# A change to a kernel

A Trainium2 kernel in raw Bass. Each change is traced through the code before it is run; then its result is given, and at the end why.

## The inputs

From the reference program:

~~~python
D_MODEL = 1024
BATCH = 1
SEQ = 512
DEPTH = 1
PLE_DIM = 256
M_HEADS = 4
M_HEAD_DIM = 128
M_WIDTH = M_HEADS * M_HEAD_DIM
M_CONV = 4
M_CHUNK = 64
DA_HEADS = 4
DA_HEAD_DIM = 64
DA_V_DIM = 2 * DA_HEAD_DIM
DA_QK_WIDTH = DA_HEADS * 2 * DA_HEAD_DIM
DA_WIDTH = DA_HEADS * DA_V_DIM
Q_BLOCK = 128
REL_BUCKETS = 32
REL_MAX_DIST = 128
D_FF = 2816
FFN_CONV = 3
N_BRANCHES = 2
EPS = 1e-6
NEG_BIG = -1e30
SPLITS = (M_WIDTH, M_WIDTH, M_WIDTH, M_WIDTH, M_HEADS, M_HEADS,
          DA_QK_WIDTH, DA_QK_WIDTH, DA_WIDTH, N_BRANCHES * D_MODEL)
IN_COLS = sum(SPLITS)
_first_inputs = first_inputs
DEPTH_2 = 2
N_MIXERS = 3
BLOCK = 128
NORM_EPS = 1e-6
SB_HEADS = 16
SB_HEAD_DIM = 64
SB_WIDTH = SB_HEADS * SB_HEAD_DIM
MLA_HEADS = 8
MLA_NOPE_DIM = 128
MLA_ROPE_DIM = 64
MLA_QK_DIM = MLA_NOPE_DIM + MLA_ROPE_DIM
MLA_V_DIM = 128
MLA_Q_RANK = 256
MLA_KV_RANK = 128
MLA_WIDTH = MLA_HEADS * MLA_V_DIM
ROPE_THETA = 10000.0
SWA_HEADS = 16
SWA_KV_HEADS = 4
SWA_HEAD_DIM = 64
H_A = 8
def setup_inputs(seed=0):
    out = dict(first_inputs(seed))
    for name, value in second_inputs(seed + 1).items():
        if name != "x":
            out[name + "_2"] = value
    for name, value in third_inputs(seed + 2).items():
        if name != "x":
            out[name + "_3"] = value
    return out
def setup_inputs(seed=0):
    import zlib
    import numpy as np
    out = dict(_drawn_inputs(seed))
    spreads = {}
    factors = {'m_conv_b': 7.518,
     'norm_ple_g': 8.0,
     'l0_norm_2': 8.0,
     'l1_norm_2': 8.0,
     'l1_q_a_norm_2': 8.0,
     'l1_kv_a_norm_2': 8.0,
     'l1_q_head_norm_2': 8.0,
     'l1_k_head_norm_2': 8.0,
     'norm_post_g_3': 23.424,
     'b_ada_3': 8.0,
     'norm_pre_g_3': 8.0,
     'sgu_ln_g_3': 6.527,
     'sgu_ln_b_3': 6.444,
     'sgu_b_3': 6.519,
     'fox_b_f_3': 3.939,
     'gnorm_a_g_3': 5.737,
     'gnorm_b_g_3': 5.94}
    for name, (base, spread) in spreads.items():
        noise = np.random.default_rng([zlib.crc32(name.encode()), seed]).standard_normal(out[name].shape)
        drawn = base * np.exp(spread * noise) if base else spread * noise
        out[name] = __import__('jax').numpy.asarray(drawn.astype(out[name].dtype))
    for name, factor in factors.items():
        out[name] = (out[name] * factor).astype(out[name].dtype)
    return out
~~~

## The kernel

This version passes the check below. Parts that the changes do not touch are left out, as marked.

~~~python
from contextlib import ExitStack
import numpy as np
import concourse.bass as bass
from concourse import mybir
F32 = mybir.dt.float32
F32R = mybir.dt.float32r
ALU = mybir.AluOpType
ACT = mybir.ActivationFunctionType
AX = mybir.AxisListType
P = 128
S = 512
D = 1024
DT = D // P
NQ = S // P
# ... lines 15 to 17 left out
CH = FT // 2
# ... lines 19 to 22 left out
SB_HEADS, SB_D = 16, 64
SB_PAIRS = SB_HEADS // 2
# ... lines 25 to 31 left out
BLK = [S - P * i for i in range(NQ)]
OFF = [0, 512, 896, 1152]
ZOFF = [0, 512, 1024, 896]
STRIPS = sum(BLK)
# ... lines 36 to 56 left out
G_SBV = G_PGATE + 4
G_SBG, G_SBQK, G_OUT2 = G_SBV + 4, G_SBV + 8, G_SBV + 16
# ... lines 59 to 66 left out
def build(nc, x_in, p_in, par_in, con_in, hot_in, rows_in, sguw_in, w_in, ada_in, rel_tmp, out, stage):
    with ExitStack() as ctx:
# ... lines 69 to 71 left out
        def sem(name):
            if name not in sems:
                sems[name] = ctx.enter_context(nc.semaphore(name))
            return sems[name]
        X = sb("X", [P, DT, S])
        HH = sb("HH", [P, DT, S], F32R)
        HL = sb("HL", [P, DT, S], F32R)
        YH = sb("YH", [P, DT, S], F32R)
        YL = sb("YL", [P, DT, S], F32R)
# ... lines 81 to 86 left out
        LBH = sb("LBH", [P, STRIPS], F32R)
        LBL = sb("LBL", [P, STRIPS], F32R)
# ... lines 89 to 91 left out
        PS = ctx.enter_context(nc.psum_tensor("PS", [P, 8, S], F32))
        PSF = PS[:, :, :].rearrange("p b n -> p (b n)")
# ... lines 94 to 101 left out
        class Carve:
# ... lines 103 to 109 left out
            def tiles(self, k, n=S):
                return self(k * n).rearrange("p (k n) -> p k n", k=k)
        a = Carve(ARENA_N - 9 * S)
        NT, NRS = a.tiles(8), a(S)
        a = Carve()
        VM, OG, QB, KB = a.tiles(NQ, M_W), a.tiles(4), a.tiles(2), a.tiles(2)
        AMB, ARG, CQ, HB = a(STRIPS), a(STRIPS), a.tiles(2), a.tiles(2)
# ... lines 117 to 119 left out
        VD, BT, QB_, KB_ = a.tiles(NQ, DA_W), a.tiles(4), a.tiles(2), a.tiles(2)
        SS, AJ, AT, HB_ = a.tiles(4), a.tiles(2), a.tiles(2), a.tiles(2)
        SQB_, RSB_, TB_, HOT = a(S), a(S), a(S), a(2 * NREL)
        a = Carve()
        GS, MIX, MT = a.tiles(4), a.tiles(8), a.tiles(2)
        a = Carve()
        CV, GE, GT = a.tiles(4), a.tiles(2), a.tiles(2)
        ada_at = a.at
        ADA = [a(2048) for _ in range(3)]
        PIN = a.tiles(2)
        ACC = ARENA[:, ada_at:ada_at + DT * S].rearrange("p (k n) -> p k n", k=DT)
        a = Carve()
        PPR, PSG = a.tiles(8), a.tiles(2)
        a = Carve()
        SV, SG, SQ_, SK_ = a.tiles(NQ, D), a.tiles(8), a.tiles(2), a.tiles(2)
        AZ, LB, ST = [a(STRIPS) for _ in range(2)], [a(STRIPS) for _ in range(2)], a(S)
        a = Carve()
        LV, LG, SQR = a.tiles(NQ, D), a.tiles(8), a.tiles(4)
        RAW = QKT0 = a.tiles(4)
        QKT = [QKT0, a.tiles(4)]
        RK, KBASE = a(S), a(S)
        PB, PT = a.tiles(2), a.tiles(2)
# ... lines 142 to 144 left out
        UG, VGT, FV = a.tiles(4), a.tiles(NQ, 512), a.tiles(NQ, 512)
        LNB, SGW, SGB = a.tiles(2), a(1024).rearrange("p (h i) -> p h i", h=8), a(512).rearrange("p (q i) -> p q i", q=4)
        YA, YB = a.tiles(4), a.tiles(4)
        FQ, FK = a.tiles(2), a.tiles(2)
        PB_, PT_ = a.tiles(2), a.tiles(2)
# ... lines 150 to 153 left out
        def psb(b, rows=slice(0, P)):
            return PS[rows, b, :]
# ... lines 156 to 207 left out
        def _(pool):
            def low(g, s):
                pool.wait_ge(sem("w_hi"), g + 1)
                nc.gpsimd.tensor_tensor(WL[s][:, :], WT[s][:, :], WH[s][:, :].bitcast(F32),
                                        ALU.subtract).then_inc(sem("w_lo"), 1)
# ... lines 213 to 219 left out
        def _(pe):
            n = dict(phase=0, sq=0, h=0, pending=False)
            tiles = [0]
# ... lines 223 to 226 left out
            def open_panel(g):
                pe.wait_ge(sem("w_lo"), g + 1)
                return g
            def take():
                t = tiles[0]
                tiles[0] += 1
                b = t % 2
                if t >= 2:
                    pe.wait_ge(sem(f"a_free{b}"), t // 2)
                return b
            def exact3(o, w, r, first, last):
                i0 = nc.tensor.matmul(o, w[0], r[0], start=first, stop=False, skip_group_check=True)
                nc.tensor.matmul(o, w[0], r[1], start=False, stop=False, skip_group_check=True)
                i2 = nc.tensor.matmul(o, w[1], r[0], start=False, stop=last, skip_group_check=True)
                return i0, i2
            def wtile(s, kt, ncol, k, c0, c1, base=0):
                w = lambda t: t[s][:, base + k * ncol + c0:base + k * ncol + c1]
                return w(WH), w(WL)
            def used(g, i0):
                if not (isinstance(g, int) and g == 0):
                    i0.then_inc(sem("w_used"), 1)
            def feature_tiles(g, s, kt, ncol, rh, rl, cols, base=0, first_of_panel=True, bank=None, done="a_done"):
                for j, c in enumerate(cols):
                    b = take() if bank is None else bank(j)
                    for k in range(kt):
                        if kt == DT:
                            h_tile(k)
                        i0, i2 = exact3(psb(b), wtile(s, kt, ncol, k, c, c + P, base), (rh(k), rl(k)), k == 0, k == kt - 1)
                        if first_of_panel and j == 0 and k == 0:
                            used(g, i0)
                    i2.then_inc(sem(done), 1)
            def token_tiles(g, s, kt, ncol, width, nt):
                per = S // width
                for t0 in range(0, NQ, per):
                    for c in range(0, ncol, width):
                        b = take()
                        for q in range(per):
                            tok = slice(P * (t0 + q), P * (t0 + q + 1))
                            for k in range(kt):
                                h_tile(k)
                                i0, i2 = exact3(PS[:, b, q * width:(q + 1) * width], (nt[0][:, k, tok], nt[1][:, k, tok]),
                                                wtile(s, kt, ncol, k, c, c + width), k == 0, k == kt - 1)
                                if t0 == 0 and c == 0 and q == 0 and k == 0:
                                    used(g, i0)
                        i2.then_inc(sem("a_done"), 1)
            h_hi, h_lo = (lambda k: HH[:, k, :]), (lambda k: HL[:, k, :])
# ... lines 273 to 290 left out
            def panel_h(g):
                open_panel(g)
                feature_tiles(g, g % 2, 8, 256, h_hi, h_lo, (0, P))
            def v_panel(g):
                open_panel(g)
                token_tiles(g, g % 2, 8, 256, 256, (HH, HL))
            def out_gemm(g0, ready=True):
                for g in range(g0, g0 + 4):
                    open_panel(g)
                    feature_tiles(g, g % 2, 8, 256, y_hi, y_lo, (0, P))
# ... lines 301 to 306 left out
            open_panel(G_IF)
            feature_tiles(G_IF, G_IF % 2, 8, P, h_hi, h_lo, (0,))
            for g in (G_VM, G_VM + 1):
                v_panel(g)
            for g in (G_OG, G_OG + 1):
                panel_h(g)
# ... lines 313 to 317 left out
            panel_h(G_MQK)
            pe.wait_ge(sem("u_ready"), 2)
            for h in range(M_HEADS):
# ... lines 321 to 329 left out
                for i in range(NQ + 1):
                    if i == 2:
                        if h < M_HEADS - 1:
                            panel_h(G_MQK + h + 1)
# ... lines 334 to 363 left out
            panel_h(G_DQK)
            pe.wait_ge(sem("relrow_ready"), 1)
            for h in range(DA_HEADS):
                pe.wait_ge(sem("dqk_ready"), 2 * (h + 1))
                for step in range(NQ + 2):
                    if step == 1:
                        if h < DA_HEADS - 1:
                            panel_h(G_DQK + h + 1)
# ... lines 372 to 408 left out
            for jp in range(4):
                for q in range(2):
                    panel_h(G_MERGE + 3 * jp + q)
                g = open_panel(G_MERGE + 3 * jp + 2)
                ym = lambda k, o=0: YH[:, k + o, :]
                for j in range(2):
                    for br in range(2):
                        feature_tiles(g, g % 2, 4, 256, lambda k: YH[:, 4 * br + k, :], lambda k: YL[:, 4 * br + k, :],
# ... lines 417 to 420 left out
            def ffn(g0, ada_on):
                t0 = tiles[0]
                def up(c, par_g):
                    for q in range(4):
                        g = g0 + (3 * c - 1 if not (isinstance(c, int) and c == 0) else 0) + q // 2
                        s = (par_g + q // 2) % 2
                        if q % 2 == 0:
                            open_panel(g)
# ... lines 429 to 432 left out
                        for k in range(8):
                            h_tile(k)
                            i0, i2 = exact3(psb(b), wtile(s, 8, 256, k, P * (q % 2), P * (q % 2) + P), (h_hi(k), h_lo(k)), k == 0, k == 7)
                            if q % 2 == 0 and k == 0:
                                used(g, i0)
                        i2.then_inc(sem("a_done"), 1)
                down0 = n.get("down", 0)
                b0 = (8 * CH + 4) * (down0 // CH)
                def down(c, s, last=False):
                    g = g0 + 3 * c + 4 - (2 if last else 0)
                    open_panel(g)
                    pe.wait_ge(sem("g_ready"), down0 + c + 1)
                    for j in range(8):
                        b = 4 + j % 4
                        pe.wait_ge(sem("b_read"), b0 + 8 * c + j + 1)
                        for k in range(2):
                            i0, i2 = exact3(psb(b), wtile(s, 2, D, k, P * j, P * j + P), (YH[:, k, :], YL[:, k, :]), k == 0, k == 1)
                            if j == 0 and k == 0:
                                used(g, i0)
                        i2.then_inc(sem("b_done"), 1)
# ... lines 453 to 476 left out
                tiles[0] = t0 + 4 * CH
# ... lines 478 to 482 left out
            open_panel(G_PLE)
            feature_tiles(G_PLE, G_PLE % 2, 2, D, lambda k: YH[:, 2 + k, :], lambda k: YL[:, 2 + k, :], [P * j for j in range(8)])
            norm()
            for g in range(G_PGATE, G_PGATE + 4):
                panel_h(g)
                if g > G_PGATE:
                    square(2 * (g - G_PGATE) - 2)
                    square(2 * (g - G_PGATE) - 1)
            norm(first=6, ready=False)
            if stage == 2:
                return
            norm()
            for g in range(G_SBV, G_SBV + 4):
                v_panel(g)
            for g in range(G_SBG, G_SBG + 4):
                panel_h(g)
            panel_h(G_SBQK)
            pe.wait_ge(sem("conr_ready"), 1)
            for p in range(SB_PAIRS):
                pe.wait_ge(sem("sqk_ready"), 2 * (p + 1))
                if p:
                    pe.wait_ge(sem("so_read"), 2 * p)
                for i in (0, 1, 3, 2):
                    for e in range(2):
                        b0, r = 2 + 3 * e, slice(64 * e, 64 * e + 64)
                        z = PSF[:, S * b0 + ZOFF[i]:S * b0 + ZOFF[i] + BLK[i]]
                        nc.tensor.matmul(z, SK_[r, p % 2, P * i:P * (i + 1)], SQ_[r, p % 2, P * i:S], start=i != 3, stop=False,
                                         skip_group_check=True)
                for e in range(2):
                    for i in range(NQ):
                        o = S * (2 + 3 * e) + ZOFF[i]
# ... lines 514 to 531 stand in the diff
                        w = 2 * p + e
                        m = nc.tensor.matmul(PS[64 * e:64 * e + 64, 2 + 3 * e, P * i:S], SV[:, i, 64 * w:64 * w + 64],
                                             AZ[e][:, ZOFF[i]:ZOFF[i] + BLK[i]], start=i == 0, stop=i == NQ - 1, skip_group_check=True)
                        if i == NQ - 1:
                            m.then_inc(sem("so_ready"), 1)
            pe.wait_ge(sem("sy_ready"), SB_PAIRS)
            end_phase()
            out_gemm(G_OUT2)
            if stage == 3:
                return
            def attention(w, score, pb, pt, vcols, out_ap, out_free, meanwhile=None):
                for step in range(NQ + 2):
                    if step == 2 and meanwhile:
                        meanwhile()
                    if step < NQ:
                        v = NQ * w + step
                        if v >= 2:
                            pe.wait_ge(sem("pe_exp"), n["att"] + v - 1)
                        score(step, PS[:, 2 + step % 2, 0:P * (step + 1)]).then_inc(sem("s_ready"), 1)
                    if 1 <= step <= NQ:
                        j = step - 1
                        v = NQ * w + j
                        pe.wait_ge(sem("pn_ready"), n["att"] + v + 1)
                        if v >= 2:
                            pe.wait_ge(sem("pt_ready"), n["att"] + v - 1)
                        for kb in range(j + 1):
                            m = nc.tensor.transpose(PS[:, 4 + j % 2, P * kb:P * (kb + 1)], pb[:, j % 2, P * kb:P * (kb + 1)], IDENT)
                        m.then_inc(sem("ptr_ready"), 1)
                    if step >= 2:
# ... lines 561 to 569 left out
            open_panel(G_LAT)
            feature_tiles(G_LAT, G_LAT % 2, 8, 256, h_hi, h_lo, (0, P))
            open_panel(G_LAT + 1)
            feature_tiles(G_LAT + 1, (G_LAT + 1) % 2, 8, 256, h_hi, h_lo, (0, P))
            for g in range(G_MLG, G_MLG + 4):
                panel_h(g)
            for k0, k1 in ((0, 2), (2, 3)):
                b = take()
# ... lines 578 to 580 left out
                m.then_inc(sem("a_done"), 1)
            pe.wait_ge(sem("lat_ready"), 1)
            open_panel(G_MLV)
            s = G_MLV % 2
            for t in range(NQ):
                for c in range(2):
                    b = take()
                    i0, i2 = exact3(psb(b), (HH[:, 2, P * t:P * (t + 1)], HL[:, 2, P * t:P * (t + 1)]),
                                    (WH[s][:, S * c:S * (c + 1)], WL[s][:, S * c:S * (c + 1)]), True, True)
                    if t == 0 and c == 0:
                        used(G_MLV, i0)
                    i2.then_inc(sem("a_done"), 1)
            def mla_head(h):
                g = open_panel(G_MLH + h)
                s = g % 2
                feature_tiles(g, s, 2, 256, h_hi, h_lo, (0, P))
                feature_tiles(g, s, 1, P, lambda k: HH[:, 2, :], lambda k: HL[:, 2, :], (0,), base=512, first_of_panel=False)
                pe.wait_ge(sem("hsq_ready"), 3 * (h + 1))
                b = take()
                nc.tensor.matmul(psb(b), ONES, SQR[:, 2, :], start=True, stop=False)
                nc.tensor.matmul(psb(b), ONES[0:64, :], SQR[0:64, 3, :], start=False, stop=True).then_inc(sem("a_done"), 1)
                b = take()
# ... lines 603 to 606 left out
                m.then_inc(sem("a_done"), 1)
# ... lines 608 to 632 left out
            for g in (G_U, G_U + 1):
                panel_h(g)
            for g in (G_VG, G_VG + 1, G_FV, G_FV + 1):
                v_panel(g)
            open_panel(G_FF)
            feature_tiles(G_FF, G_FF % 2, 8, P, h_hi, h_lo, (0,))
            pe.wait_ge(sem("ln_ready"), NQ)
            pe.wait_ge(sem("sgw_ready"), 1)
            for q in range(4):
                b = take()
# ... lines 643 to 647 left out
                m.then_inc(sem("a_done"), 1)
            panel_h(G_FQK)
            pe.wait_ge(sem("ncum_ready"), 1)
            for p in range(FOX_HEADS // 2):
                pe.wait_ge(sem("fqk_ready"), 2 * (p + 1))
                for e in range(2):
# ... lines 654 to 663 left out
                    attention(w, score, PB_, PT_, lambda kb: FV[:, kb, 64 * w:64 * w + 64],
                              lambda j: PS[64 * e:64 * e + 64, 6 + p % 2, P * j:P * (j + 1)], out_free,
                              meanwhile=(lambda: panel_h(G_FQK + p + 1)) if e == 0 and p < FOX_HEADS // 2 - 1 else None)
            for q in range(2):
                b = take()
# ... lines 669 to 671 left out
                m.then_inc(sem("a_done"), 1)
# ... lines 673 to 679 left out
        def _(act):
            n = dict(phase=0, nt=0, ms=0, att=0, x=0)
            tiles = [0]
# ... lines 683 to 686 left out
            def f(o, i, fn, **kw):
                return nc.scalar.activation(o, i, fn, **kw)
            def high(g, s):
# ... lines 690 to 692 left out
                nc.scalar.copy(WH[s][:, :], WT[s][:, :]).then_inc(sem("w_hi"), 1)
            def next_panel(g):
                if g + 1 < n_panels:
                    high(g + 1, (g + 1) % 2)
            def take():
                t = tiles[0]
                tiles[0] += 1
                act.wait_ge(sem("a_done"), t + 1)
                return t % 2
            def skip(k):
                tiles[0] += k
            def free(i, b):
                i.then_inc(sem(f"a_free{b}"), 1)
# ... lines 706 to 712 left out
            def norm(src=X, first=0, split=True, shift=None):
# ... lines 714 to 718 left out
                f(NRS, psb(3), ACT.Sqrt, scale=1.0 / D, bias=par("eps")).then_inc(sem("root_ready"), 1)
                if split:
                    for k in range(DT):
                        act.wait_ge(sem("nt_ready"), n["nt"] + k + 1)
                        if shift is None:
                            i = nc.scalar.copy(HH[:, k, :], NT[:, k, :])
# ... lines 725 to 728 left out
            def out_gemm(g0, src=X, **kw):
                for q in range(4):
                    next_panel(g0 + q)
# ... lines 732 to 735 left out
            def v_panel(g, dst, c0):
                next_panel(g)
                for q in range(2):
                    b = take()
                    free(nc.scalar.copy(dst[:, 2 * q:2 * q + 2, c0:c0 + 256], PS[:, b, :].rearrange("p (t n) -> p t n", t=2)), b)
            def gate_panel(g, dst, fn):
                next_panel(g)
                for q in range(2):
                    b = take()
                    free(f(dst[q], psb(b), fn), b)
# ... lines 746 to 750 left out
            next_panel(G_IF)
            skip(1)
            act.wait_ge(sem("az_ready"), 1)
            f(LROW[4][0:4, :], LROW[4][0:4, :], ACT.Exp, scale=-1.0)
# ... lines 755 to 761 left out
            nc.scalar.copy(COLS[:, 32:48], PS[:, 7, 0:16]).then_inc(sem("ucol_ready"), 1)
            next_panel(G_MQK)
# ... lines 764 to 768 left out
            def m_root():
                act.wait_ge(sem("mms"), n.setdefault("mms", 0) + 1)
                n["mms"] += 1
                f(RSB, psb(7), ACT.Sqrt, scale=1.0 / P, bias=par("eps")).then_inc(sem("mrs_ready"), 1)
            silus(0)
            for h in range(M_HEADS):
                act.wait_ge(sem("eg_mm"), h + 1)
                f(EGB, psb(7), ACT.Exp).then_inc(sem("eg_ready"), 1)
                for i in range(NQ):
                    act.wait_ge(sem("arg_ready"), NQ * h + i + 1)
                    f(ARG[:, OFF[i]:OFF[i] + BLK[i]], ARG[:, OFF[i]:OFF[i] + BLK[i]], ACT.Exp).then_inc(sem("dm_ready"), 1)
                if h < M_HEADS - 1:
                    next_panel(G_MQK + h + 1)
# ... lines 782 to 794 left out
            f(COLS[:, 25:27], COLS[:, 25:27], ACT.Exp).then_inc(sem("lame_ready"), 1)
# ... lines 796 to 799 left out
            def qk_copy(g, Q, K, w, name, scale=1.0):
                next_panel(g)
                for dst, sc in ((Q, scale), (K, 1.0)):
                    b = take()
                    f(dst[:, w % 2, :], psb(b), ACT.Copy, scale=sc).then_inc(sem(f"a_free{b}"), 1)
                act.drain().then_inc(sem(name), 2)
            def d_root():
# ... lines 807 to 809 left out
                f(RSB_, psb(7), ACT.Sqrt, scale=1.0 / (P * c), bias=par("eps_da")).then_inc(sem("drs_ready"), 1)
            def at_copy(v, j):
                act.wait_ge(sem("tr_ready"), v + 1)
                nc.scalar.copy(AT[:, j % 2, 0:P * (j + 1)], PS[:, 4 + j % 2, 0:P * (j + 1)]).then_inc(sem("at_ready"), 1)
            qk_copy(G_DQK, QB_, KB_, 0, "dqk_ready")
            for h in range(DA_HEADS):
                for step in range(NQ + 2):
                    if step == 1:
                        if h < DA_HEADS - 1:
                            qk_copy(G_DQK + h + 1, QB_, KB_, h + 1, "dqk_ready")
                        if h:
                            d_root()
                    if step < NQ:
                        j = step
                        for c in range(2):
# ... lines 825 to 827 left out
                            f(sl, sl, ACT.Exp, bias=COLS[:, 16 + u % 4:17 + u % 4],
# ... lines 829 to 837 left out
            for jp in range(4):
# ... lines 839 to 841 left out
                next_panel(G_MERGE + 3 * jp + 2)
# ... lines 843 to 846 left out
            def ffn(g0, conv):
                t0 = tiles[0]
                e0 = n.setdefault("ge", 0)
                v0 = n.setdefault("cv", 0)
                def mid(c):
                    for q in range(2):
# ... lines 853 to 855 left out
                        else:
                            act.wait_ge(sem("a_done"), t0 + 4 * c + q + 1)
                            b = (t0 + q) % 2
                            free(f(GE[:, q, :], psb(b), ACT.Silu), b)
                def hi(k, gk):
# ... lines 861 to 863 left out
                    nc.scalar.copy(WH[s][:, :], WT[s][:, :]).then_inc(sem("w_hi"), 1)
# ... lines 865 to 885 left out
                next_panel(g0 + 3 * CH - 1)
                tiles[0] = t0 + 4 * CH
                n["ge"] = e0 + 2 * CH
                if conv:
                    n["cv"] = v0 + 2 * CH
            f(COLS[:, 8:16], PAR[:, POFF["c"]:POFF["c"] + 8], ACT.Silu).then_inc(sem("c_ready"), 1)
            ffn(G_FFN1, True)
            if stage == 1:
                return
            next_panel(G_PLE)
            for j in range(8):
                b = take()
                free(nc.scalar.copy(PPR[:, j, :], psb(b)), b)
            norm()
            for q in range(4):
                next_panel(G_PGATE + q)
                for e in range(2):
                    k = 2 * q + e
                    b = take()
                    if k >= 2:
                        act.wait_ge(sem("pg_used"), k - 1)
                    f(PSG[:, e, :], psb(b), ACT.Sigmoid).then_inc(sem(f"a_free{b}"), 1)
                    act.drain().then_inc(sem("pg_ready"), 1)
                if q:
                    squares(X, 2 * q - 2, 2 * q)
            norm(first=6, split=False)
            if stage == 2:
                return
            norm()
            for q in range(4):
                v_panel(G_SBV + q, SV, 256 * q)
            for q in range(4):
# ... lines 918 to 938 stand in the diff
                return
            def attention(w, pb, pt, scale, meanwhile=None):
                for step in range(NQ + 2):
                    if step == 2 and meanwhile:
                        meanwhile()
                    if step < NQ:
                        v = n["att"] + NQ * w + step
                        act.wait_ge(sem("nm_ready"), v + 1)
                        if NQ * w + step >= 2:
                            act.wait_ge(sem("ptr_ready"), v - 1)
                        f(pb[:, step % 2, 0:P * (step + 1)], PS[:, 2 + step % 2, 0:P * (step + 1)], ACT.Exp, scale=scale(step),
                          bias=COLS[:, 16 + step:17 + step], accum_out=COLS[:, step:step + 1]).then_inc(sem("pe_exp"), 1)
                    if step >= 2:
                        j = step - 2
                        act.wait_ge(sem("ptr_ready"), n["att"] + NQ * w + j + 1)
                        nc.scalar.copy(pt[:, j % 2, 0:P * (j + 1)], PS[:, 4 + j % 2, 0:P * (j + 1)]).then_inc(sem("pt_ready"), 1)
            for q in range(2):
                next_panel(G_LAT + q)
                for e in range(2):
                    b = take()
                    k = 2 * q + e
                    f(SQR[:, k, :], psb(b), ACT.Square)
                    free(nc.scalar.copy(RAW[:, k, :] if k < 3 else KBASE, psb(b)), b)
            act.drain().then_inc(sem("lsq_ready"), 1)
            for q in range(4):
                gate_panel(G_MLG + q, [LG[:, 2 * q, :], LG[:, 2 * q + 1, :]], ACT.Silu)
            b = take()
            free(f(RQ, psb(b), ACT.Sqrt, scale=1.0 / Q_RANK, bias=par("eps")), b)
            b = take()
            free(f(RK, psb(b), ACT.Sqrt, scale=1.0 / KV_RANK, bias=par("eps")), b)
            act.drain().then_inc(sem("lroot_ready"), 1)
            next_panel(G_MLV)
            for t in range(NQ):
                for c in range(2):
                    b = take()
                    free(nc.scalar.copy(LV[:, t, S * c:S * (c + 1)], psb(b)), b)
            def mla_head(h):
                next_panel(G_MLH + h)
                if h == 0:
                    act.wait_ge(sem("lat_ready"), 1)
                for k in range(3):
                    b = take()
                    i = f(SQR[:, k, :], psb(b), ACT.Square)
                    i.then_inc(sem("hsq_ready"), 1)
                    if k != 1:
                        free(f(QKT[h % 2][:, k, :], psb(b), ACT.Copy, scale=par("qn_g" if k == 0 else "kn_g")), b)
                b = take()
                free(f(RK, psb(b), ACT.Sqrt, scale=1.0 / MLA_QK, bias=par("eps")), b)
                b = take()
                free(f(COLS[:, 48 + 4 * (h % 2):52 + 4 * (h % 2)], PS[:, b, 0:4], ACT.Sqrt, scale=1.0 / MLA_QK, bias=par("eps")), b)
# ... lines 989 to 1006 left out
            for q in range(2):
                next_panel(G_VG + q)
                for e in range(2):
                    b = take()
                    free(f(VGT[:, 2 * e:2 * e + 2, 256 * q:256 * q + 256], PS[:, b, :].rearrange("p (t n) -> p t n", t=2),
# ... lines 1012 to 1015 left out
            next_panel(G_FF)
            skip(1)
            act.wait_ge(sem("fz_ready"), 1)
            f(NCUM[0:8, :], NCUM[0:8, :], ACT.Exp, scale=-1.0)
# ... lines 1020 to 1024 left out
            qk_copy(G_FQK, FQ, FK, 0, "fqk_ready")
            for p in range(FOX_HEADS // 2):
                for e in range(2):
                    attention(2 * p + e, PB_, PT_, lambda j: FOX_D ** -0.5,
                              (lambda: qk_copy(G_FQK + p + 1, FQ, FK, p + 1, "fqk_ready")) if e == 0 and p < FOX_HEADS // 2 - 1 else None)
# ... lines 1030 to 1033 left out
            for q in range(2):
                b = take()
                free(f(FQ[:, q, :], psb(b), ACT.Sqrt, scale=1.0 / 512, bias=par("eps")), b)
# ... lines 1037 to 1043 left out
        def _(dve):
            n = dict(phase=0, root=0, hh=0, att=0)
            tiles = [0]
            ts, tt, stt = nc.vector.tensor_scalar, nc.vector.tensor_tensor, nc.vector.scalar_tensor_tensor
# ... lines 1048 to 1051 left out
            def take():
                t = tiles[0]
                tiles[0] += 1
                dve.wait_ge(sem("a_done"), t + 1)
                return t % 2
            def skip(k):
                tiles[0] += k
            def free(i, b):
                i.then_inc(sem(f"a_free{b}"), 1)
# ... lines 1061 to 1065 left out
            def norm(gain, shift=None):
                root()
                for k in range(DT + 1):
                    if k < DT:
                        stt(out=NT[:, k, :], in0=X[:, k, :], scalar=gain(k), in1=NRS, op0=ALU.mult, op1=ALU.mult).then_inc(sem("nt_ready"), 1)
                    if k:
                        dve.wait_ge(sem("hh_ready"), n["hh"] + k)
                        hh = HH[:, k - 1, :].bitcast(F32)
                        if shift is None:
                            i = tt(HL[:, k - 1, :], NT[:, k - 1, :], hh, ALU.subtract)
                        else:
                            i = stt(out=HL[:, k - 1, :], in0=NT[:, k - 1, :], scalar=shift(k - 1), in1=hh, op0=ALU.add, op1=ALU.subtract)
# ... lines 1078 to 1081 left out
            def split(src, k, done=None):
                nc.vector.tensor_copy(YH[:, k, :], src)
                dve.drain()
                i = tt(YL[:, k, :], src, YH[:, k, :].bitcast(F32), ALU.subtract)
                if done:
                    i.then_inc(sem(done), 1)
            def add_out(dst, first=False):
                for k in range(8):
                    b = take()
                    if first:
                        free(nc.vector.tensor_copy(dst[:, k, :], psb(b)), b)
                    else:
                        free(tt(dst[:, k, :], psb(b), dst[:, k, :], ALU.add), b)
                    new()
            def conv(dst, b, taps, bias, w):
                ts(dst, psb(b), w(taps - 1), bias, ALU.mult, ALU.add)
                for d in range(1, taps):
                    dve.drain()
                    i = stt(out=dst[:, d:S], in0=PS[:, b, 0:S - d], scalar=w(taps - 1 - d), in1=dst[:, d:S], op0=ALU.mult, op1=ALU.add)
                return i
            def log_sigmoid_begin(z, az, name):
                stt(out=az, in0=z, scalar=-1.0, in1=z, op0=ALU.mult, op1=ALU.max).then_inc(sem(name), 1)
# ... lines 1104 to 1107 left out
            b = take()
            nc.vector.tensor_copy(z, PS[32:36, b, :])
            free(ts(li, PS[0:4, b, :], par("b_i", 0, slice(0, 4)), None, ALU.add), b)
            dve.drain()
            ts(z, z, par("b_f", 0, slice(0, 4)), None, ALU.add)
            dve.drain()
            log_sigmoid_begin(z, az, "az_ready")
            ts(z, z, 0.0, None, ALU.min)
# ... lines 1116 to 1118 left out
            tt(z, z, az, ALU.subtract)
# ... lines 1120 to 1123 left out
            tt(u, li, cum, ALU.subtract).then_inc(sem("u_ready"), 1)
# ... lines 1125 to 1129 left out
            ts(nm, li, -1.0, None, ALU.mult)
            dve.drain()
            tt(negm, nm, cum, ALU.subtract)
            dve.drain().then_inc(sem("u_ready"), 1)
            skip(4 + 4)
            def m_conv(h):
                for q in range(2):
                    b = take()
# ... lines 1138 to 1141 left out
                    free(i, b)
                    dve.drain().then_inc(sem("mcv_ready"), 1)
            def m_finish(h):
# ... lines 1145 to 1147 left out
                stt(out=TB, in0=HB[:, h % 2, :], scalar=par("m_norm", h), in1=RSB, op0=ALU.mult, op1=ALU.mult)
# ... lines 1149 to 1155 left out
            for h in range(M_HEADS):
                dve.wait_ge(sem("mb_ready"), h + 1)
                for i in range(NQ):
                    ts(ARG[:, OFF[i]:OFF[i] + BLK[i]], PS[:, 2, P * i:S], COLS[:, 32 + 4 * i + h:33 + 4 * i + h], 0.0,
                       ALU.add, ALU.min).then_inc(sem("arg_ready"), 1)
                for i in range(NQ):
# ... lines 1162 to 1166 left out
                    stt(out=AMB[:, o:o + BLK[i]], in0=PS[:, 3 + i % 2, 0:BLK[i]], scalar=float(P) ** -0.5, in1=ARG[:, o:o + BLK[i]],
# ... lines 1168 to 1174 left out
                stt(out=EGB, in0=psb(6), scalar=-1.0, in1=EGB, op0=ALU.mult, op1=ALU.max)
# ... lines 1176 to 1195 left out
            tt(COLS[:, 24:25], COLS[:, 26:27], COLS[:, 25:26], ALU.subtract)
            dve.drain()
            ts(COLS[:, 24:25], COLS[:, 24:25], -LAM_INIT, None, ALU.add)
            skip(4 + 8)
            dve.wait_ge(sem("bt_dma"), 16)
            def d_finish(h):
# ... lines 1202 to 1204 left out
                stt(out=TB_, in0=HB_[:, h % 2, :], scalar=par("da_norm", h), in1=RSB_, op0=ALU.mult, op1=ALU.mult)
# ... lines 1206 to 1208 left out
            for h in range(DA_HEADS):
                for step in range(NQ + 1):
                    if step < NQ:
                        j = step
                        w = P * (j + 1)
                        for c in range(2):
# ... lines 1215 to 1217 left out
                            stt(out=SS[:, u % 4, 0:w], in0=PS[:, 2 + c, 0:w], scalar=DA_D ** -0.5, in1=bias,
# ... lines 1219 to 1222 left out
                            ts(COLS[:, 16 + u % 4:17 + u % 4], COLS[:, 20 + u % 4:21 + u % 4], -1.0, None, ALU.mult).then_inc(sem("dnm_ready"), 1)
                    if step:
# ... lines 1225 to 1236 left out
                        ts(AJ[:, j % 2, 0:w], SS[:, u % 4, 0:w], r0, None, ALU.mult)
                        dve.drain()
                        stt(out=AJ[:, j % 2, 0:w], in0=SS[:, (u + 1) % 4, 0:w], scalar=r1, in1=AJ[:, j % 2, 0:w],
# ... lines 1240 to 1251 left out
            for jp in range(4):
                skip(4)
                dve.wait_ge(sem("gs_ready"), jp + 1)
                for j in range(2):
                    dst = MIX[:, 2 * jp + j, :]
                    b = take()
                    free(tt(dst, psb(b), GS[:, 2 * j, :], ALU.mult), b)
                    b = take()
                    free(tt(MT[:, j, :], psb(b), GS[:, 2 * j + 1, :], ALU.mult), b)
# ... lines 1261 to 1267 left out
            for k in range(8):
                i = tt(YL[:, k, :], MIX[:, k, :], YH[:, k, :].bitcast(F32), ALU.subtract)
# ... lines 1270 to 1272 left out
            def ffn(gain, shift, conv_on, dst):
                norm(gain, shift)
                t0 = tiles[0]
# ... lines 1276 to 1279 left out
                def up(c):
                    if conv_on:
                        for q in range(4):
                            b = (t0 + q) % 2
                            dve.wait_ge(sem("a_done"), t0 + 4 * c + q + 1)
                            k = 2 * c + (q if q < 2 else FT + q - 2)
                            i = conv(CV[:, q, :], b, 3, par("fconv_b", k), lambda j: par("fconv_w", 2 * FT * j + k))
                            free(i, b)
                            if q >= 2:
                                dve.drain().then_inc(sem("cv_ready"), 1)
                    else:
                        dve.drain()
                        for q in range(2):
                            dve.wait_ge(sem("a_done"), t0 + 4 * c + 2 + q + 1)
                            b = (t0 + q) % 2
                            free(tt(GT[:, q, :], psb(b), GE[:, q, :], ALU.mult), b)
                def product(c):
# ... lines 1297 to 1304 left out
                    for q in range(2):
                        i = tt(YL[:, q, :], GT[:, q, :], YH[:, q, :].bitcast(F32), ALU.subtract)
# ... lines 1307 to 1321 left out
                if conv_on:
# ... lines 1323 to 1326 left out
                    for k in range(2):
                        i = tt(YL[:, 2 + k, :], PIN[:, k, :], YH[:, 2 + k, :].bitcast(F32), ALU.subtract)
                    i.then_inc(sem("p_ready"), 1)
                down(CH - 1, last=True)
                tiles[0] = t0 + 4 * CH
                n["down"] = down0 + CH
            ffn(lambda k: par("norm_ffn", k), None, True, X)
            dve.wait_ge(sem("ada_used"), NADA)
            tt(MOD[:, :], PS[:, 2, 0:72], PAR[:, POFF["b_ada"]:POFF["b_ada"] + 72], ALU.add)
            dve.drain()
            for s in range(3):
                sc, gt = MOD[:, 24 * s + 8:24 * s + 16], MOD[:, 24 * s + 16:24 * s + 24]
                stt(out=sc, in0=sc, scalar=1.0, in1=PAR[:, POFF["pre"] + 8 * s:POFF["pre"] + 8 * s + 8], op0=ALU.add, op1=ALU.mult)
                stt(out=gt, in0=gt, scalar=1.0, in1=PAR[:, POFF["post"] + 8 * s:POFF["post"] + 8 * s + 8], op0=ALU.add, op1=ALU.mult)
            dve.drain()
            for s in (0, 2):
                gt = MOD[:, 24 * s + 16:24 * s + 24]
                ts(gt, gt, 0.5, None, ALU.mult)
            if stage == 1:
                dve.drain().then_inc(sem("x_final"), 1)
                return
            norm(lambda k: par("norm_ple", k))
            skip(8 + 8)
            for k in range(8):
                dve.wait_ge(sem("pg_ready"), k + 1)
                tt(PSG[:, k % 2, :], PSG[:, k % 2, :], PPR[:, k, :], ALU.mult)
                dve.drain()
                tt(X[:, k, :], X[:, k, :], PSG[:, k % 2, :], ALU.add).then_inc(sem("pg_used"), 1)
                new()
            root()
            for k in range(DT):
                stt(out=X[:, k, :], in0=X[:, k, :], scalar=par("norm_final", k), in1=NRS, op0=ALU.mult, op1=ALU.mult)
                new()
            if stage == 2:
                dve.drain().then_inc(sem("x_final"), 1)
                return
# ... lines 1363 to 1383 stand in the diff
                    w = 2 * p + e
                    r = slice(64 * e, 64 * e + 64)
                    dve.wait_ge(sem("so_ready"), w + 1)
                    tt(ST[r, :], PS[r, 2 + 3 * e, :], SG[r, p, :], ALU.mult).then_inc(sem("so_read"), 1)
                dve.drain()
                split(ST, p, "sy_ready")
                dve.drain()
            end_phase()
            add_out(X)
            if stage == 3:
                dve.drain().then_inc(sem("x_final"), 1)
                return
            def attention(w, pb, scale, meanwhile=None):
                for step in range(NQ + 1):
                    if step == 2 and meanwhile:
                        meanwhile()
                    if step < NQ:
                        v = n["att"] + NQ * w + step
                        dve.wait_ge(sem("s_ready"), v + 1)
                        nc.vector.tensor_reduce(COLS[:, 20 + step:21 + step], PS[:, 2 + step % 2, 0:P * (step + 1)], AX.X, ALU.max)
                        dve.drain()
                        ts(COLS[:, 16 + step:17 + step], COLS[:, 20 + step:21 + step], scale(step), -1.0, ALU.mult, ALU.mult)\
                            .then_inc(sem("nm_ready"), 1)
                    if step:
                        j = step - 1
                        v = n["att"] + NQ * w + j
                        dve.wait_ge(sem("pe_exp"), v + 1)
                        nc.vector.reciprocal(COLS[:, 4 + j:5 + j], COLS[:, j:j + 1])
                        dve.drain()
                        ts(pb[:, j % 2, 0:P * (j + 1)], pb[:, j % 2, 0:P * (j + 1)], COLS[:, 4 + j:5 + j], None, ALU.mult).then_inc(sem("pn_ready"), 1)
            norm(lambda k: par("l1_norm", k))
            skip(4 + 8 + 2 + 8)
            dve.wait_ge(sem("a_done"), tiles[0] - 10)
# ... lines 1417 to 1420 left out
            for k in range(3):
                g = par("q_a", k) if k < 2 else par("kv_a")
                stt(out=RAW[:, k, :], in0=RAW[:, k, :], scalar=g, in1=RQ if k < 2 else RK, op0=ALU.mult, op1=ALU.mult)
# ... lines 1424 to 1427 left out
            for k in range(3):
                i = tt(HL[:, k, :], RAW[:, k, :], HH[:, k, :].bitcast(F32), ALU.subtract)
            TRIG = con("trig")
            stt(out=KBASE, in0=KBASE, scalar=par("kr_g"), in1=TRIG, op0=ALU.mult, op1=ALU.mult)
# ... lines 1432 to 1438 left out
            def mla_head(h):
                QK = QKT[h % 2]
                skip(1)
                b = take()
                dve.wait_ge(sem("hsq_ready"), 3 * h + 2)
                free(stt(out=QK[:, 1, :], in0=psb(b), scalar=par("qr_g"), in1=TRIG, op0=ALU.mult, op1=ALU.mult), b)
# ... lines 1445 to 1449 left out
                ts(COLS[:, 56 + 4 * (h % 2):60 + 4 * (h % 2)], COLS[:, 56 + 4 * (h % 2):60 + 4 * (h % 2)], MLA_QK ** -0.5, None, ALU.mult)
# ... lines 1451 to 1471 left out
            def post(s):
                root()
                for k in range(DT + 1):
                    if k < DT:
                        stt(out=NT[:, k, :], in0=ACC[:, k, :], scalar=mod(s, 2)(k), in1=NRS, op0=ALU.mult, op1=ALU.mult)
# ... lines 1477 to 1496 left out
            b = take()
            z = YB[0:8, 1, :]
            free(ts(z, PS[0:8, b, :], par("fox_bf", 0, slice(0, 8)), None, ALU.add), b)
            dve.drain()
            log_sigmoid_begin(z, NCUM[0:8, :], "fz_ready")
            ts(z, z, 0.0, None, ALU.min)
# ... lines 1503 to 1505 left out
            tt(z, z, NCUM[0:8, :], ALU.subtract)
# ... lines 1507 to 1509 left out
            ts(NCUM[0:8, :], NCUM[0:8, :], -float(FOX_D) ** 0.5, None, ALU.mult)
# ... lines 1511 to 1514 left out
            for t in range(NQ):
                ts(VGT[:, t, :], VGT[:, t, :], STAT[:, 24 + 2 * t:25 + 2 * t], STAT[:, 44 + t:45 + t], ALU.subtract, ALU.mult)
# ... lines 1517 to 1522 left out
            for q in range(4):
                b = take()
                bias = SGB[:, q, :].unsqueeze(1).to_broadcast([P, NQ, P])
                free(tt(YA[:, q, :].rearrange("p (t i) -> p t i", t=NQ), PS[:, b, :].rearrange("p (t i) -> p t i", t=NQ), bias, ALU.add), b)
# ... lines 1527 to 1542 left out
            for q, (src, g) in enumerate(((YA, "gn_a"), (YB, "gn_b"))):
                for k in range(4):
                    stt(out=src[:, k, :], in0=src[:, k, :], scalar=par(g, k), in1=FQ[:, q, :], op0=ALU.mult, op1=ALU.mult)
# ... lines 1546 to 1549 left out
            for k in range(8):
                i = tt(YL[:, k, :], (YA if k < 4 else YB)[:, k % 4, :], YH[:, k, :].bitcast(F32), ALU.subtract)
# ... lines 1552 to 1577 left out
def weight_stream(a):
    out = []
    w = a["w_in"]
    q0, k0, v0, o0, i0, f0, dq, dk, dv, ga = np.cumsum([0, 512, 512, 512, 512, 4, 4, 512, 512, 512])
    out += list(pack(w, [cols((i0, i0 + 4), (-1, 28), (f0, f0 + 4), (-1, 92))]))
# ... lines 1583 to 1599 left out
    out += list(pack(w, [cols((P * p, P * p + P), (D + P * p, D + P * p + P)) for p in range(SB_PAIRS)]))
# ... lines 1601 to 1705 left out
~~~

## The check

Each version is built for the chip and then run in the instruction-level simulator with its race detector on. The run must end, and the outputs must be finite and agree with the reference within bounds. A version can fail by a data race, a semaphore race, a deadlock, NaN or inf, wrong values, a read of memory that it has not written, or a refusal by the build. The simulator fills memory that was never written with NaN and refuses most reads of bytes that still belong to an earlier tile.

## Change 1, to the kernel above

~~~diff
--- before.py
+++ after.py
@@ -514,18 +514,28 @@
                         m = nc.tensor.matmul(PSF[:, o:o + P], IDENT_R, NOTS_R, start=False, stop=False, skip_group_check=True)
                     m.then_inc(sem("z_ready"), 1)
                 if p < SB_PAIRS - 1:
-                    panel_h(G_SBQK + p + 1)
+                    g = open_panel(G_SBQK + p + 1)
+                    feature_tiles(g, g % 2, 8, 256, h_hi, h_lo, (0,))
+                    bk = take()
+                    for k in range(5):
+                        exact3(psb(bk), wtile(g % 2, 8, 256, k, P, 2 * P), (h_hi(k), h_lo(k)), k == 0, False)
                 for e in range(2):
                     w = 2 * p + e
                     b0 = 2 + 3 * e
-                    pe.wait_ge(sem("sl_ready"), w + 1)
-                    for i in range(NQ):
-                        for j in range(i, NQ):
-                            o = S * b0 + ZOFF[i] + P * (j - i)
-                            for part in (LBH, LBL):
+                    pe.wait_ge(sem("slh_ready"), w + 1)
+                    for part, name in ((LBH, "sfh_ready"), (LBL, "sf_ready")):
+                        if part is LBL:
+                            pe.wait_ge(sem("sl_ready"), w + 1)
+                        for i in range(NQ):
+                            for j in range(i, NQ):
+                                o = S * b0 + ZOFF[i] + P * (j - i)
                                 m = nc.tensor.matmul(PSF[:, o:o + BLK[j]], TRI_R if j == i else ONES_R, part[:, ZOFF[j]:ZOFF[j] + BLK[j]],
                                                      start=False, stop=j == NQ - 1 and part is LBL, skip_group_check=True)
-                    m.then_inc(sem("sf_ready"), 1)
+                        m.then_inc(sem(name), 1)
+                if p < SB_PAIRS - 1:
+                    for k in range(5, 8):
+                        i0, i2 = exact3(psb(bk), wtile(g % 2, 8, 256, k, P, 2 * P), (h_hi(k), h_lo(k)), False, k == 7)
+                    i2.then_inc(sem("a_done"), 1)
                 pe.wait_ge(sem("sa_ready"), 2 * p + 2)
                 for i in range(NQ):
                     for e in range(2):
@@ -918,21 +928,33 @@
                 gate_panel(G_SBG + q, [SG[:, 2 * q, :], SG[:, 2 * q + 1, :]], ACT.Silu)
             qk_copy(G_SBQK, SQ_, SK_, 0, "sqk_ready", scale=SB_D ** -0.5)
             for p in range(SB_PAIRS):
-                for e in range(2):
-                    act.wait_ge(sem("z_ready"), 2 * p + e + 1)
-                    f(AZ[e], PSF[:, S * (2 + 3 * e):S * (2 + 3 * e) + STRIPS], ACT.Abs).then_inc(sem("saz_ready"), 1)
+                act.wait_ge(sem("z_ready"), 2 * p + 1)
+                f(AZ[0], PSF[:, S * 2:S * 2 + STRIPS], ACT.Abs).then_inc(sem("sabs_ready"), 1)
                 act.drain()
-                for e in range(2):
-                    f(AZ[e], AZ[e], ACT.Exp, scale=-1.0)
+                f(AZ[0], AZ[0], ACT.Exp, scale=-1.0)
+                act.wait_ge(sem("saz_ready"), p + 1)
+                f(AZ[1], AZ[1], ACT.Exp, scale=-1.0)
                 act.drain()
                 for e in range(2):
                     f(AZ[e], AZ[e], ACT.Ln, bias=1.0).then_inc(sem("sln_ready"), 1)
+                for e in range(2):
+                    w = 2 * p + e
+                    act.wait_ge(sem("slb_ready"), w + 1)
+                    if w:
+                        act.wait_ge(sem("sfh_ready"), w)
+                        act.wait_ge(sem("sl_ready"), w)
+                    nc.scalar.copy(LBH[:, :], LB[e]).then_inc(sem("slh_ready"), 1)
                 if p < SB_PAIRS - 1:
-                    qk_copy(G_SBQK + p + 1, SQ_, SK_, p + 1, "sqk_ready", scale=SB_D ** -0.5)
+                    next_panel(G_SBQK + p + 1)
+                    free(f(SQ_[:, (p + 1) % 2, :], psb(take()), ACT.Copy, scale=SB_D ** -0.5), tiles[0] % 2 ^ 1)
                 for e in range(2):
                     act.wait_ge(sem("sf_ready"), 2 * p + e + 1)
                     b0 = 2 + 3 * e
                     f(AZ[e], PSF[:, S * b0:S * b0 + STRIPS], ACT.Exp).then_inc(sem("sa_ready"), 1)
+                if p < SB_PAIRS - 1:
+                    b = take()
+                    free(nc.scalar.copy(SK_[:, (p + 1) % 2, :], psb(b)), b)
+                    act.drain().then_inc(sem("sqk_ready"), 2)
             end_phase()
             out_gemm(G_OUT2)
             if stage == 3:
@@ -1363,21 +1385,22 @@
             norm(lambda k: par("l0_norm", k))
             skip(8 + 8 + 2 * SB_PAIRS)
             for p in range(SB_PAIRS):
+                dve.wait_ge(sem("z_ready"), 2 * p + 2)
+                zp = PSF[:, S * 5:S * 5 + STRIPS]
+                ts(LB[1], zp, -1.0, 0.0, ALU.mult, ALU.min)
+                dve.drain()
+                stt(AZ[1], LB[1], -2.0, zp, ALU.mult, ALU.subtract).then_inc(sem("saz_ready"), 1)
+                dve.wait_ge(sem("sabs_ready"), p + 1)
+                ts(LB[0], PSF[:, S * 2:S * 2 + STRIPS], -1.0, 0.0, ALU.mult, ALU.min)
+                for e in range(2):
+                    dve.wait_ge(sem("sln_ready"), 2 * p + e + 1)
+                    dve.drain()
+                    tt(LB[e], LB[e], AZ[e], ALU.subtract).then_inc(sem("slb_ready"), 1)
                 for e in range(2):
                     w = 2 * p + e
-                    b0 = 2 + 3 * e
-                    zp = PSF[:, S * b0:S * b0 + STRIPS]
-                    dve.wait_ge(sem("saz_ready"), w + 1)
-                    ts(LB[e], zp, -1.0, 0.0, ALU.mult, ALU.min)
-                for e in range(2):
-                    w = 2 * p + e
-                    dve.wait_ge(sem("sln_ready"), w + 1)
-                    dve.drain()
-                    tt(LB[e], LB[e], AZ[e], ALU.subtract)
+                    dve.wait_ge(sem("slh_ready"), w + 1)
                     if w:
                         dve.wait_ge(sem("sf_ready"), w)
-                    dve.drain()
-                    nc.vector.tensor_copy(LBH[:, :], LB[e])
                     dve.drain()
                     tt(LBL[:, :], LB[e], LBH[:, :].bitcast(F32), ALU.subtract).then_inc(sem("sl_ready"), 1)
                 for e in range(2):
~~~

### Trace

1. The diff in order.
- PE, K half split: the panel becomes a Q tile through `feature_tiles`, then `bk = take()` and k 0..4 of the K tile. WH/WL and banks 0/1.
- PE, suffix sums: split into an LBH pass gated by `slh_ready` that signals `sfh_ready`, and an LBL pass gated by `sl_ready` that signals `sf_ready`. Banks 2-4 and 5-7.
- PE, K tile k 5..7, then `a_done`.
- ACT: Abs only for e=0 (`sabs_ready`), Exp of AZ[1] after `saz_ready`, LBH copy on ACT (`slh_ready`), Q copy early, K copy late with `sqk_ready` +2.
- DVE: LB[1] and |z| for e=1 into AZ[1], LB[0], `slb_ready`, then LBL.

2. Tile parity and banks. PE takes Q then K per pair, and ACT takes Q then K. Does `free(f(..., psb(take()), ...), tiles[0] % 2 ^ 1)` free the right bank? Arguments evaluate left to right, so `tiles[0]` is t+1 at the second. `%` binds before `^`: t=20 gives 21%2^1 = 0, and t=21 gives 22%2^1 = 1. Both equal t%2. PE `take` for `bk` waits on the K tile two back, freed by ACT at the end of the previous pair. PE had already passed `sqk_ready` 2(p+1), which follows that. DVE still skips 2 per pair, and two tiles per pair remain.

3. The open K group. k=0 has start, k 1..7 do not, and k=7 has stop. Between them the matmuls write banks 2-7 only, all with `start=False`. The Trainium skill's page on PSUM says a first matmul clears bits only in its own bank and quadrants, so the partial K sum survives. `wtile(g % 2, 8, 256, k, P, 2 * P)` matches the old second column c=P. `h_tile` is absent, but the Q tile of the same panel has passed all eight.

4. Weight buffers. Can panel g be overwritten before k 5..7? `used` fires on the Q tile's first matmul, which frees only g-1's buffer. `next_panel(g)` fills (g+1)%2. Buffer g%2 is refilled for g+2 by `next_panel(g+1)`, one pair later, after `z_ready` of p+1, which PE signals after k=7 in queue order. The wait inside `high` is left out, but this order holds without it; the DMA into WT is not a PE operand.

5. |z| on DVE. LB[1] = min(-z,0). For z=3: LB=-3, (-3)(-2)-3 = 3. For z=-3: LB=0, 0+3 = 3. For a large mask value, doubling and subtracting stays exact and finite. A drain stands between `ts(LB[1])` and `stt`. The positional order out, in0, scalar, in1, op0, op1 equals the keyword order used elsewhere. One input is in PSUM and one in SBUF, which is legal. The output is SBUF.

6. AZ[1] ownership. Could DVE write it while PE still reads it from pair p-1? PE's SV matmuls end with `so_ready`, and DVE waited `so_ready` 2p in pair p-1. ACT reads AZ[1] after `saz_ready` p+1. The Ln result goes to DVE via `sln_ready` 2p+2. ACT's later Exp from PSUM into AZ[e] comes after its own waits on `slb_ready`, so DVE's reads are done. For AZ[0], Abs, drain, Exp, drain, Ln is ordered. At p=0, `z_ready` 2 comes after the V, gate and first Q/K projections; the arena's earlier contents are consumed by then.

7. PSUM sharing between ACT and DVE. Abs reads offsets 1024..2303, banks 2-4. DVE concurrently reads 2560..3839, banks 5-7. DVE touches banks 2-4 only after `sabs_ready` p+1. Abs at `z_ready` 2p+1 may overlap PE's NOTS matmuls in banks 5-7, different banks. DVE waits `z_ready` 2p+2 before reading them. ACT's Q read is from its bank while PE fills the other one. No bank is shared.

8. PE adding LBH to z after DVE has read z. For e=0: `ts(LB[0])`, drain, `tt` with `slb_ready` 2p+1, ACT copy, `slh_ready`, PE. For e=1 the reads precede `slb_ready` 2p+2 likewise. ACT's Abs precedes its own copy through the drain. The order is closed.

9. LBH and LBL reuse, p=0. w=0: ACT copies after slb 1, slh=1; PE LBH pass, sfh=1; DVE subtract, sl=1; PE LBL pass, sf=1. w=1: ACT waits slb 2, sfh 1, sl 1, so both readers of the old LBH are done. DVE waits slh 2 and sf 1, so LBL is free. p=1, w=2: sfh 2 and sl 2. Last, w=15: sfh 15, sl 15, sf 15. Each count matches one increment per w, each from one engine.

10. LB reuse. LB[1] is rewritten at p+1 after DVE itself waited `slh_ready` 2p+2, so ACT's copy has ended. LB[0] is the same with 2p+1. The drain before the LBL subtract covers LB written by `tt`.

11. Deadlock. ACT now waits on `sfh_ready` 2p+1 before `next_panel(g)`. PE must reach the LBH pass without that call: `open_panel(g)` needs w_lo g+1, whose high half was made by `next_panel(g-1)` one pair earlier, or by the first `qk_copy` at p=0. PE's Q tile bank was freed the pair before. PE finishes sf, then K k 5..7, then waits on `sa_ready`. ACT exps on sf and then takes K, already coming. DVE's saz needs only `z_ready`. At p=7 the panel parts are skipped on both sides. No cycle is found.

12. Q/K buffers. SQ_[(p+1)%2] was last read by pair p-1's z matmuls, before `z_ready` 2p+1. SK_ is the same. `sqk_ready` +2 sits on a drain after both copies, so PE's wait 2(p+1) is met only with both in place.

13. LBH is now rounded by an ACT copy into an F32R tensor, as HH is; LBL subtracts those actual bytes, so hi + lo still represents LB. The changed accumulation order is a rounding matter. Four new semaphore names are added; the full count is left out.

14. Forecast: the check should pass. The riskiest new access is ACT's overwrite of LBH for w+1 while PE and DVE still read w; `act.wait_ge(sem("sfh_ready"), w)` and `act.wait_ge(sem("sl_ready"), w)` close it.

Verdict before the run: it passes the check (chance of passing: 90 in 100).

### Result

The version passed the check. It also gave the right result on a Trainium2 chip.

## Why change 1 passed

A near version failed with a data race:

~~~text
RaceCondition: Single-core race (core 0)
WRITE(LBH) without proper synchronization with prior op READ(LBH) which is DVE instruction #764, but this WRITE is only synchronized with DVE instructions through #763.
Prior Instruction I-12626 : DVE TensorTensor out=[dt.float32r@LBL_set:[[1280, 128], [1, 1280]]] in=[dt.float32@ARENA_set+12800:[[17472, 128], [1, 1280]], dt.float32@LBH_set:[[1280, 128], [1, 1280]]] op=AluOpType.subtract  update:S[sl_ready]++1
Current Instruction I-10008 : ACT TensorCopy wait:S[sfh_ready]>=1 out=[dt.float32r@LBH_set:[[1280, 128], [1, 1280]]] in=[dt.float32@ARENA_set+14080:[[17472, 128], [1, 1280]]]  update:S[slh_ready]++1
~~~

From that version to this one:

~~~diff
--- before.py
+++ after.py
@@ -943,4 +943,5 @@
                     if w:
                         act.wait_ge(sem("sfh_ready"), w)
+                        act.wait_ge(sem("sl_ready"), w)
                     nc.scalar.copy(LBH[:, :], LB[e]).then_inc(sem("slh_ready"), 1)
                 if p < SB_PAIRS - 1:
~~~

The weakest place is the single LBH buffer, now filled by ACT for w+1 while two engines may still read w: PE in the LBH pass, and DVE in `tt(LBL[:, :], LB[e], LBH[:, :].bitcast(F32), ALU.subtract)`. Before the change DVE itself made the copy, behind its own earlier subtract and a `dve.drain()`, so moving the copy to ACT removed that ordering.

`act.wait_ge(sem("sfh_ready"), w)` covers PE only, because PE raises it after the LBH pass, which needs only `slh_ready`. For the second head of a pair, as at w=1, the wait on `slb_ready` w+1 does not cover the subtract either: DVE issues both `slb_ready` increments before the LBL loop. `act.wait_ge(sem("sl_ready"), w)` closes it, since that increment is attached to the subtract.

The near version lacks only that line. Its message shows the w=1 copy, `wait:S[sfh_ready]>=1`, writing LBH against DVE #764, the subtract that updates `sl_ready`, with synchronization only through #763 (likely the second `slb_ready` subtract).

The rule comes from the message and the code: a writer must wait, directly or through another engine that has waited, on every other engine that still reads the buffer. The Trainium skill's overview agrees that engines order themselves only through semaphores. The full version gave the right result on the chip; the near version's chip behaviour is not run.

The trace in hindsight. Steps 9 and 14 decided it: for w=1 ACT waits `slb_ready` 2, `sfh_ready` 1 and `sl_ready` 1, and step 14 named this overwrite as the riskiest access. The recount holds through w=15. Step 5 guesses at the mask's size ("For a large mask value"), because the contents of `NOTS_R` are not printed; steps 3 and 4 touch `h_tile` and the body of `high`, also left out, and step 13's semaphore total is not printed either. The pass settles, for this run, the doubts about the open K group, the reuse of AZ and LB, and the new wait order.

To carry over. When a copy into a shared buffer moves to another engine, list every reader of the old contents, the engine that used to do the copy included, and find a wait on a semaphore that each reader raises after its read.
